# A change to a kernel

A Trainium2 kernel in raw Bass. Each change is traced through the code before it is run; then its result is given, and at the end why.

## The inputs

From the reference program:

~~~python
D_MODEL = 1024
BATCH = 1
SEQ = 512
DEPTH = 1
GRID_W = 64
CTX_LEN = 256
EPS = 1e-6
N_MOD = 6
SSD_EXPAND = 2
D_SSD = SSD_EXPAND * D_MODEL
SSD_HEADDIM = 64
SSD_HEADS = D_SSD // SSD_HEADDIM
SSD_GROUPS = 4
SSD_HPG = SSD_HEADS // SSD_GROUPS
SSD_STATE = 128
SSD_CONV = 3
SSD_CHUNK = 128
D_BC = SSD_GROUPS * SSD_STATE
D_XBC = D_SSD + 2 * D_BC
DT_MIN = 1e-3
DT_MAX = 1e-1
ATT_HEADS = 16
ATT_KV_HEADS = 4
ATT_GROUP = ATT_HEADS // ATT_KV_HEADS
ATT_HEADDIM = 64
WINDOW = 128
ATT_BLOCK = 128
D_Q = ATT_HEADS * ATT_HEADDIM
D_KV = ATT_KV_HEADS * ATT_HEADDIM
ROPE_BASE = 10000.0
D_FF = 2816
FFN_CONV = 3
N_BRANCH = 2
Z0 = 0
XBC0 = Z0 + D_SSD
DT0 = XBC0 + D_XBC
Q0 = DT0 + 2 * SSD_HEADS
K0 = Q0 + D_Q
V0 = K0 + D_KV
G0 = V0 + D_KV
D_IN = G0 + N_BRANCH * D_MODEL
DEPTH_2 = 4
N_MIXERS = 3
N_SGU_LAYERS = (DEPTH_2 + 2) // 3
N_RWKV_LAYERS = (DEPTH_2 + 1) // 3
N_MLA_LAYERS = DEPTH_2 // 3
RMS_EPS = 1e-6
SGU_WIDTH = 2 * D_MODEL
SGU_CHUNK = 128
SGU_GROUPS = 8
MLA_ROPE = 64
def setup_inputs(seed=0):
    out = dict(first_inputs(seed))
    for name, value in second_inputs(seed + 1).items():
        if name != "x":
            out[name + "_2"] = value
    return out
def setup_inputs(seed=0):
    import zlib
    import numpy as np
    out = dict(_drawn_inputs(seed))
    spreads = {}
    factors = {'ctx': 3.501,
     'b_mod': 4.769,
     'norm1_g': 3.985,
     'norm2_g': 3.273,
     'ssd_conv_b': 8.0,
     'ssd_d': 26.944,
     'ssd_norm_g': 6.044,
     'att_sink': 8.0,
     'ffn_conv_b': 8.0,
     'ctx_2': 4.617,
     'c_ctx_2': 2.815,
     'sgu_gain_2': 8.0,
     'sgu_b_s_2': 8.0,
     'rwkv_w_lora1_2': 4.47,
     'rwkv_w_lora2_2': 4.64,
     'rwkv_a0_2': 8.0,
     'rwkv_k_k_2': 8.0,
     'rwkv_k_a_2': 8.0,
     'rwkv_ln_gain_2': 8.0,
     'rwkv_ln_bias_2': 8.0,
     'mla_q_norm_2': 8.0,
     'mla_kv_norm_2': 8.0,
     'mla_w_uq_2': 3.778,
     'mla_qk_gain_q_2': 8.0,
     'mla_qk_gain_k_2': 8.0}
    for name, (base, spread) in spreads.items():
        noise = np.random.default_rng([zlib.crc32(name.encode()), seed]).standard_normal(out[name].shape)
        drawn = base * np.exp(spread * noise) if base else spread * noise
        out[name] = __import__('jax').numpy.asarray(drawn.astype(out[name].dtype))
    for name, factor in factors.items():
        out[name] = (out[name] * factor).astype(out[name].dtype)
    return out
~~~

## The kernel

This version passes the check below. Parts that the changes do not touch are left out, as marked.

~~~python
from contextlib import ExitStack
import concourse.bass as bass
import numpy as np
from concourse import mybir
from concourse.alu_op_type import AluOpType as ALU
F32 = mybir.dt.float32
ACT = mybir.ActivationFunctionType
AX = mybir.AxisListType
P = 128
D = 1024
KD = D // P
TL, TC = 512, 256
# ... lines 13 to 32 left out
CH = 64
BLK = 32
NBLK = 2 * T // CH
NC = T // CH
LORA = 64
MH, NOPE, ROPE, VD = 16, 128, 64, 128
# ... lines 39 to 81 left out
    row, col = (t // GRID_W).astype(np.float32), (t % GRID_W).astype(np.float32)
# ... lines 83 to 87 left out
        half, lo = f % 32, f % 32 < 16
# ... lines 89 to 116 left out
def prepare(inp):
    g = {n: np.asarray(v) for n, v in inp.items()}
    rows = lambda v: np.broadcast_to(v.reshape(1, -1), (P, v.size))
    half = lambda v: np.concatenate([v, v]).reshape(P, 1)
# ... lines 121 to 169 left out
    two = lambda a: np.concatenate([a, a], 0).astype(np.float32)
# ... lines 171 to 175 left out
def prepare2(g, a, ktile):
# ... lines 177 to 187 left out
    both = lambda w: tiles(np.concatenate([w[0], w[1]], 1))
# ... lines 189 to 200 left out
    both = lambda w: np.concatenate([w[0::2], w[1::2]], 3).reshape(MH // 2, P, -1)
    heads = np.zeros((MH, P, Mla.WORDS), np.float32)
# ... lines 203 to 213 left out
        self.psum = ctx.enter_context(nc.psum_tensor("psum", [P, 8, 512], F32))
# ... lines 215 to 243 left out
    def bank(self, b, n=512, at=0):
        return self.psum[:, b, at:at + n]
# ... lines 246 to 265 left out
        self.chip, self.dram, self.n, self.words = chip, chip.dram[name], n, words
# ... lines 267 to 288 left out
    last = None
    for n, (w, x) in enumerate(pairs):
        last = nc.tensor.matmul(out, w, x, start=(n == 0), stop=(n == len(pairs) - 1))
# ... lines 292 to 300 left out
        self.chip, self.nc = chip, chip.nc
# ... lines 302 to 318 left out
        for at, name in ((A_VEC, "vec"), (A_CONST, "const"), (A_XL, "x_in"), (A_XC, "ctx1_in")):
# ... lines 320 to 349 left out
class Modulation(Stage):
    def __init__(self, chip, weights, n, conds, bias, out_at):
# ... lines 352 to 356 left out
        self.rows = chip.view(A_WORK, n, 512)[0:2]
        self.cond_ready, self.copied, self.turned = (chip.sem(weights + s) for s in ("_cond", "_copied", "_turned"))
    def sync(self, sp):
        self.w.load(sp)
    def scalar(self, act):
# ... lines 362 to 365 left out
        def body(i, u):
            self.w.summed(act, i, u)
            a.activation(one(self.rows, 2 * i + u), self.chip.bank(u)[0:2], ACT.Copy).then_inc(self.copied, 1)
        pairs(act, self.n, body)
    def tensor(self, pe):
# ... lines 371 to 382 left out
        last.then_inc(self.turned, 1)
    def vector(self, dve):
        dve.wait_ge(self.turned, 1)
# ... lines 386 to 388 left out
class SideModulation:
# ... lines 390 to 395 left out
        self.chip, self.nc = chip, chip.nc
        self.slot = [chip.view(SIDE + b * D, D) for b in range(self.SLOTS)]
        self.rows = chip.view(SIDE + self.SLOTS * D, 3, D)
        self.banks = chip.psum[:, 6:8].rearrange("p b w -> p (b w)")
        self.sums = chip.view(A_SIDE, self.SLOTS, 2)
# ... lines 401 to 404 left out
    def rows_of(self, pool):
        pool.dma_start(self.rows.rearrange("p c k -> p (c k)"), self.chip.dram["cond_rows"]).then_inc(self.rows_in, 16)
    def silu(self, act, host):
        act.wait_ge(self.rows_in, 16 * host + 16)
        self.nc.scalar.activation(self.rows, self.rows, ACT.Silu).then_inc(self.rows_ready, 1)
# ... lines 410 to 424 left out
        before = len(steps[0]) if u == 1 else 0
        earlier = before if kinds[0] == kind else 0
# ... lines 427 to 451 left out
class Norm(Stage):
# ... lines 453 to 458 left out
        at = self.work
# ... lines 460 to 464 left out
    def scalar(self, act):
# ... lines 466 to 472 left out
        done = 0
        for job, n, squares, rms, inv, factor, k, t in self.places():
            if job.get("shift") is not None:
                for i in range(k):
                    act.wait_ge(self.scaled, done + i + 1)
                    a.activation(job["out"][:, i], job["out"][:, i], ACT.Identity, bias=job["shift"][:, i:i + 1])
            done += k
    def tensor(self, pe):
        done = 0
        for job, n, squares, rms, inv, factor, k, t in self.places():
            for i in range(k):
                pe.wait_ge(self.squared, done + i + 1)
# ... lines 485 to 630 left out
class SsdStates(Stage):
# ... lines 632 to 638 left out
        self.state = [chip.view(SSDW + d * D_SSD, 4, 512) for d in range(2)]
# ... lines 640 to 652 left out
    def sync(self, sp):
        def body(i, d, c, n):
            sp.wait_ge(self.updated, 4 * n + 4)
            sp.dma_start(self.chip.dram["states"][bass.ds(n, 1)].rearrange("o p w -> (o p) w"),
                         self.state[d].rearrange("p g w -> p (g w)")).then_inc(self.stored, 16)
        self.passes(sp, body)
        sp.wait_ge(self.stored, 16 * 2 * self.STEPS + 16)
    def scalar(self, act):
        a = self.nc.scalar
        def body(i, d, c, n):
# ... lines 663 to 666 left out
            act.wait_ge(self.turned, 5 * n + 5)
# ... lines 668 to 678 left out
    def tensor(self, pe):
        t = self.nc.tensor
        ident = self.chip.const("ident")
        def body(i, d, c, n):
# ... lines 683 to 687 left out
            for m in range(20):
# ... lines 689 to 691 left out
                if m % 4 == 3:
                    last.then_inc(self.turned, 1)
# ... lines 694 to 698 left out
    def vector(self, dve):
# ... lines 700 to 702 left out
        def body(i, d, c, n):
# ... lines 704 to 708 left out
            for g in range(GROUPS):
                dve.wait_ge(self.turned, 5 * n + g + 1)
# ... lines 711 to 713 left out
            for g in range(GROUPS):
                dve.wait_ge(self.shrunk, 4 * n + g + 1)
                dve.wait_ge(self.summed, 4 * n + g + 1)
                v.tensor_tensor(self.state[d][:, g], self.state[d][:, g], self.chip.bank(g), ALU.add).then_inc(self.updated, 1)
        dve.sem_inc(self.stored, 16)
        self.passes(dve, body)
class SsdOutput(Stage):
# ... lines 721 to 726 left out
        self.state = [chip.view(SSDW + (1 + d) * D_SSD, D_SSD) for d in range(2)]
        at = SSDW + 3 * D_SSD
# ... lines 729 to 778 left out
    def tensor(self, pe):
        t = self.nc.tensor
        c = self.chip
        for i in range(0, 4):
            meet(pe, self.met, i)
            pe.wait_ge(self.x_staged, i + 1)
            for m in range(16):
# ... lines 786 to 788 left out
                if m % 4 == 3:
                    last.then_inc(self.turned, 1)
# ... lines 791 to 826 left out
    def vector(self, dve):
# ... lines 828 to 830 left out
        for i in range(0, 4):
# ... lines 832 to 834 left out
            for g in range(GROUPS):
                dve.wait_ge(self.turned, 4 * i + g + 1)
# ... lines 837 to 846 left out
            def out(q):
                dve.wait_ge(self.multiplied, 16 * i + 2 * q + 2)
                for m in range(2):
                    tile = 2 * q + m
                    last = v.scalar_tensor_tensor(self.xbc[:, tile, bass.ds(i * P + 2 * P, P)], self.chunk[:, tile],
                                                  c.vec("ssd_d", tile, 1), self.y_bank(q, m), ALU.mult, ALU.add)
                last.then_inc(self.evac, 1)
# ... lines 854 to 914 left out
class Attention(Stage):
# ... lines 916 to 920 left out
        at = ATT + KD * TL
# ... lines 922 to 957 left out
    def tensor(self, pe):
# ... lines 959 to 998 left out
        for g in range(KV):
            scores(g, 0, range(4))
            pe.drain().then_inc(self.w.used(g % 2), 1)
            for n in range(4):
# ... lines 1003 to 1009 left out
                done = sum([4, 5, 5, 4][:n])
                for j, tile in enumerate(self.key_tiles(n)):
# ... lines 1012 to 1016 left out
                    last.then_inc(self.turned, 1)
# ... lines 1018 to 1023 left out
                for j, tile in enumerate(self.key_tiles(n)):
                    pe.wait_ge(self.pt_out, self.PT_PER * g + done + j + 1)
# ... lines 1026 to 1030 left out
    def scalar(self, act):
# ... lines 1032 to 1050 left out
        for g in range(KV):
            context(g, 0, range(4))
            for n in range(4):
# ... lines 1054 to 1064 left out
                done = sum([4, 5, 5, 4][:n])
                for j in range(len(self.key_tiles(n))):
                    act.wait_ge(self.turned, self.PT_PER * g + done + j + 1)
                    a.activation(self.pt[:, j], c.bank(4 + (done + j) % 2), ACT.Copy).then_inc(self.pt_out, 1)
# ... lines 1069 to 1077 left out
    def vector(self, dve):
        v, c = self.nc.vector, self.chip
        dve.wait_ge(self.tables_in, 32)
        def rotate(g):
            for n in range(3):
                to = self.k[:, TC:T] if n == 0 else self.q[n - 1]
# ... lines 1084 to 1087 left out
                v.tensor_tensor(to, to, self.raw[n], ALU.add).then_inc(self.rotated, 1)
# ... lines 1089 to 1105 left out
        def out(g, n):
            dve.wait_ge(self.summed, 4 * g + n + 1)
            v.tensor_copy(self.y[:, 2 * g:2 * g + 2, P * n:P * n + P], c.bank(6, 2 * P).rearrange("p (m q) -> p m q", q=P)
                          ).then_inc(self.out, 1)
# ... lines 1110 to 1138 left out
        at = ATT + KD * TL
# ... lines 1140 to 1183 left out
    def __init__(self, chip, name, kt, y, gate, y_ctx=None, gate_ctx=None):
# ... lines 1185 to 1227 left out
        self.half = self.kt // 2
# ... lines 1229 to 1235 left out
        at = 0
# ... lines 1237 to 1314 left out
        at = FFN_G + KF * TL
# ... lines 1316 to 1468 left out
        self.sums = chip.view(A_SMALL, 4, nt)
# ... lines 1470 to 1507 left out
class SguMix(Stage):
# ... lines 1509 to 1516 left out
        at = SGU_V + KG * T
# ... lines 1518 to 1524 left out
        self.sums = chip.view(A_SMALL, 4, nt)
# ... lines 1526 to 1590 left out
    def vector(self, dve):
        v = self.nc.vector
        v.tensor_reduce(self.total, self.sums.rearrange("p c t -> p t c"), AX.X, ALU.add).then_inc(self.totalled, 1)
# ... lines 1594 to 1616 left out
class SguMixSeven(Stage):
# ... lines 1618 to 1626 left out
        at = SGU_V + KG * T
# ... lines 1628 to 1637 left out
        self.sums = chip.view(A_SMALL, 4, 4)
# ... lines 1639 to 1711 left out
    def vector(self, dve):
# ... lines 1713 to 1732 left out
        v.tensor_reduce(self.total, self.sums.rearrange("p c t -> p t c"), AX.X, ALU.add).then_inc(self.totalled, 1)
# ... lines 1734 to 1769 left out
def sgu_layer(chip, layer, j, nt, side=None):
# ... lines 1771 to 1808 left out
class Mla(Stage):
    WORDS = 8 * NOPE + 6 * 2 * ROPE + 2 * 2 * VD
    def __init__(self, chip):
# ... lines 1812 to 1816 left out
        at = MLAW
# ... lines 1818 to 1829 left out
        self.kr = [chip.view(x + T, T) for x in k_at]
# ... lines 1831 to 1843 left out
        (self.tables_in, self.shared, self.raw_q, self.q_squared, self.q_copied, self.q_joined, self.raw_k, self.k_squared,
         self.k_copied, self.k_joined, self.values_out, self.ssq_q, self.ssq_k, self.rooted_q, self.rooted_k, self.scaled,
         self.inverted, self.keyed, self.turned, self.rotated, self.scored, self.peaked, self.exped, self.normed,
         self.p_turned, self.pt_out, self.summed, self.out) = (
            chip.sem("mla_" + n) for n in (
                "tables_in shared raw_q q_squared q_copied q_joined raw_k k_squared k_copied k_joined values_out ssq_q ssq_k "
                "rooted_q rooted_k scaled inverted keyed turned rotated scored peaked exped normed p_turned pt_out summed "
                "out").split())
    def rows(self, h):
        return slice(ROPE * (h % 2), ROPE * (h % 2) + ROPE)
# ... lines 1854 to 1863 left out
    def tensor(self, pe):
# ... lines 1865 to 1910 left out
        def swap(i):
            pe.wait_ge(self.q_copied, 2 * i + 1)
            pe.wait_ge(self.rooted_q, 1 if i == 0 else 2 * i)
            t.matmul(c.bank(7), self.swap, self.qr[i % 2], start=True, stop=True).then_inc(self.turned, 1)
        def turn(h, n):
# ... lines 1916 to 1918 left out
            for m in range(NT):
                last = t.transpose(c.bank(4 + m // 4, P, P * (m % 4)), self.p[n % 2][:, P * m:P * m + P], c.const("ident"))
# ... lines 1921 to 1923 left out
        t.matmul(c.bank(7), self.swap, self.k_rope[:, 0:TL], start=True, stop=True).then_inc(self.turned, 1)
# ... lines 1925 to 1929 left out
        swap(0)
        for h in range(MH):
            u, i, ahead = h % 2, h // 2, h + 2 < MH
            met = min(h + 2, MH)
            if h + 1 < MH:
                rest(h + 1)
            pe.wait_ge(self.q_copied, met)
            pe.wait_ge(self.rotated, i + 2)
            pe.wait_ge(self.keyed, h + 1)
            r = self.rows(h)
            for n in range(4):
                if n == 1:
                    pe.wait_ge(self.k_copied, met)
                if n >= 2:
                    pe.wait_ge(self.exped, 4 * h + n - 1)
                q = slice(P * n, P * n + P)
                s = self.s_bank(n)
                for a, w, rot in ((0, TL, self.q_rot[i % 2]), (TL, TC, self.qr[i % 2])):
                    t.matmul(s[:, a:a + w], self.qn[u][:, q], self.kn[u][:, a:a + w], start=True, stop=False)
                    last = t.matmul(s[:, a:a + w], rot[r, q], self.kr[u][r, a:a + w], start=False, stop=True)
                last.then_inc(self.scored, 1)
                if n == 1:
                    pe.wait_ge(self.rooted_k, met)
                if n >= 1:
                    turn(h, n - 1)
            if ahead:
                pe.wait_ge(self.exped, 4 * h + 3)
                queries(h + 2)
# ... lines 1958 to 2032 left out
    def gpsimd(self, pool):
        g = self.nc.gpsimd
        pool.wait_ge(self.shared, 1)
        for h in range(MH):
            r = self.rows(h)
# ... lines 2038 to 2041 left out
    def vector(self, dve):
# ... lines 2043 to 2051 left out
        def keys(h):
            u, r = h % 2, self.rows(h)
            v.scalar_tensor_tensor(self.kn[u], self.kn[u], c.vec("gk_nope"), self.ik, ALU.mult, ALU.mult)
            v.tensor_tensor(self.kr[u][r], k[r], self.ik[r], ALU.mult).then_inc(self.keyed, 1)
        def rotate(i):
            dve.wait_ge(self.turned, i + 2)
            q_rot = self.q_rot[i % 2]
            v.tensor_tensor(q_rot, c.bank(7), self.sin, ALU.mult)
            v.tensor_tensor(self.half_turn, self.qr[i % 2], self.cos, ALU.mult)
            dve.drain()
            v.tensor_tensor(q_rot, q_rot, self.half_turn, ALU.add).then_inc(self.rotated, 1)
        dve.wait_ge(self.tables_in, 16)
        v.tensor_tensor(self.sq_rope, k, k, ALU.mult)
        dve.drain()
        v.tensor_scalar(k, k, c.vec("gk_rope"), None, ALU.mult).then_inc(self.shared, 1)
        dve.wait_ge(self.turned, 1)
        v.tensor_tensor(self.half_turn, c.bank(7), self.sin, ALU.mult)
        v.tensor_tensor(k[:, 0:TL], k[:, 0:TL], self.cos, ALU.mult)
        dve.drain()
# ... lines 2071 to 2128 left out
    both = [(h_lat, TL, 0), (h_ctx, TC, TL)]
# ... lines 2130 to 2142 left out
BATCH = 4
BATCHES = NC // BATCH
# ... lines 2145 to 2157 left out
        at = RWKV
# ... lines 2159 to 2163 left out
        at = A_W + 2 * D
        self.a_sums = {n: chip.view(at + i * self.HALF * P, self.HALF, P) for i, n in enumerate(StrassenResidual.A_SUMS)}
        at = A_W + WSLOT + 2 * D
# ... lines 2167 to 2186 left out
    def bank(self, i):
        return self.chip.bank(i, self.WIDTH)
# ... lines 2189 to 2207 left out
        for h, at, n in self.parts:
# ... lines 2209 to 2213 left out
        for h, at, n in self.parts:
# ... lines 2215 to 2335 left out
class RwkvTerms(Stage):
# ... lines 2337 to 2340 left out
        at = RWKV
        self.starts, self.strict, at = chip.view(at, T), chip.view(at + T, BLK), at + T + BLK
# ... lines 2343 to 2350 left out
        row = lambda n: chip.view(at + n * T, T)
# ... lines 2352 to 2357 left out
        at = A_HL + TERMS * T
        self.rrk, self.products = row(0), row(1)
        at += 2 * T
        self.slice = [chip.view(at + u * 2 * P, 2, P) for u in range(2)]
        assert at + 4 * P <= A_W
        at = A_W + self.w.slot(0) * WSLOT + self.w.words
        self.blocks, at = chip.view(at, NBLK, BLK), at + NBLK * BLK
        self.inverse, self.inverse_t, at = *(chip.view(at + i * BLK * BLK, BLK * BLK)[0:4 * NBLK] for i in range(2)), at + 2 * BLK * BLK
# ... lines 2366 to 2388 left out
    def each(self, eng, first, step, last):
        first(0, 0, 0)
        for i in range(0, KD // 2 - 1):
            for u in range(2):
                step(2 * i + u, u, i, True)
        step(KD - 2, 0, KD // 2 - 1, False)
        last(KD - 1, 1, KD // 2 - 1)
    def sync(self, sp):
        d = self.chip.dram
        sp.wait_ge(self.chip.stage_done, 4 * self.index)
        sp.dma_start(self.starts_strict, d["scan_const"][:, 0:T + BLK]).then_inc(self.starts_in, 16)
# ... lines 2400 to 2402 left out
        def store(m, u, i):
            to = d["terms"][3 * m:3 * m + 3]
            width = BATCH * TERMS * CH
            flat = [o.rearrange("p c n e -> p (c n e)").rearrange("p (b w) -> p b w", w=width) for o in self.out[u]]
            sp.wait_ge(self.done, m + 2)
# ... lines 2408 to 2412 left out
            sp.dma_start(to[:, :, 0].rearrange("b p w -> p b w"), flat[0]).then_inc(self.stored[u], 16)
            for b, chunks in enumerate((0, 2, 1)):
                sp.dma_start(to[b, :, 1], flat[1][:, chunks]).then_inc(self.stored[u], 16)
# ... lines 2416 to 2418 left out
        sp.dma_start(self.chip.view(self.masks_at, len(SCAN_MASKS) * CH), d["scan_const"][:, T + BLK:]).then_inc(self.masks_in, 16)
# ... lines 2420 to 2433 left out
    def store_blocks(self, sp, m):
        blocks = self.chip.dram["blocks"][m].rearrange("(q k) (i c) -> q i k c", q=4, c=BLK)
        for q in range(4):
            sp.dma_start(blocks[q], self.blocks[BLK * q:BLK * q + BLK]).then_inc(self.blocks_stored, 16)
    def gpsimd(self, pool):
# ... lines 2439 to 2442 left out
        def cut(m, u):
            g.tensor_copy(self.slice[u].rearrange("p q e -> p (q e)"), one(lora2, m)).then_inc(self.sliced, 1)
# ... lines 2445 to 2465 left out
        for m in range(KD - 1):
# ... lines 2467 to 2474 left out
            if 2 <= m <= 5:
                substitute(pool, g, self.inverse, self.inverse_products, 8 * (m - 2) + 1, min(8 * (m - 1) + 1, BLK - 1))
# ... lines 2477 to 2482 left out
    def tensor(self, pe):
# ... lines 2484 to 2488 left out
        def lora(m, u):
            pe.wait_ge(self.sliced, m + 1)
            for q in range(2):
                for d in range(2):
# ... lines 2493 to 2496 left out
                    hs = slice(LORA * d, LORA * d + LORA)
                    halves(self.lora_bank(q, d), self.slice[u][hs, q], self.mids[hs, q]).then_inc(self.lora, 1)
        def norm(m):
            pe.wait_ge(self.squared, m + 1)
            pe.wait_ge(self.done, m + 1)
# ... lines 2502 to 2510 left out
        def blocks(m, u):
            pe.wait_ge(self.done, m + 2)
            pe.sem_inc(self.pe_waited, 1)
            for d, (row, col) in enumerate(((0, 2), (2, 0))):
                o = self.out[u][d]
                for c in range(NC):
                    for r in range(2):
                        for h in range(2):
                            hs, rows, cols = slice(CH * h, CH * h + CH), CH * h + BLK * r, BLK * (NC * d + c)
                            b = slice(BLK * r, BLK * r + BLK)
                            last = t.matmul(self.wide(3)[rows:rows + BLK, cols:cols + BLK], o[hs, c, row, b], o[hs, c, col, b], start=True, stop=True)
            last.then_inc(self.block_sums, 1)
        def step(m, u, i, more):
            first(m + 1, 1 - u, i)
            pe.wait_ge(self.activated, 4 * m + 7)
            pe.sem_inc(self.pe_waited, 1)
            blocks(m, u)
        self.w.landed(pe, 0, 0)
        self.each(pe, first, step, lambda m, u, i: blocks(m, u))
        pe.drain().then_inc(self.w.used(0), 1)
    def scalar(self, act):
# ... lines 2532 to 2536 left out
        def factors(m, u, i):
# ... lines 2538 to 2544 left out
            act.wait_ge(self.done, m + 1)
# ... lines 2546 to 2554 left out
        def terms(m, u, i):
            act.wait_ge(self.stored[u], self.STORED * i + self.STORED)
            by_chunk = lambda x: x.rearrange("p (c e) -> p c e", e=CH)
            for d in range(2):
# ... lines 2559 to 2563 left out
                whole = ci[:, :, CH - 1] if d == 0 else ci[:, :, 0]
# ... lines 2565 to 2568 left out
        def step(m, u, i, more):
            terms(m, u, i)
            factors(m + 1, 1 - u, i + u)
        self.each(act, factors, step, terms)
    def vector(self, dve):
        v = self.nc.vector
        by_chunk = lambda x: x.rearrange("p (c e) -> p c e", e=CH)
        dve.sem_inc(self.done, 1)
        dve.wait_ge(self.starts_in, 16)
        def factors(m, u, i):
            dve.wait_ge(self.loaded[u], 16 * i + 16)
            v.tensor_scalar(self.kk_raw, self.x[u][:, 1], self.chip.vec_at("k_k", m), None, ALU.mult).then_inc(self.raw_done, 1)
            for d in range(2):
# ... lines 2582 to 2586 left out
                else:
                    ci = by_chunk(self.ci[d])
                    v.tensor_tensor(by_chunk(self.ce[d]), ci[:, :, CH - 1:CH].broadcast_to([P, NC, CH]), ci, ALU.subtract)
# ... lines 2590 to 2596 left out
        def terms(m, u, i):
# ... lines 2598 to 2610 left out
            dve.drain().then_inc(self.done, 1)
        def blocks(m, u, i):
            dve.wait_ge(self.blocks_stored, self.BLOCKS_STORED * m + self.BLOCKS_STORED)
            dve.wait_ge(self.block_sums, m + 1)
            v.tensor_tensor(self.blocks, self.wide(3).rearrange("p (k c) -> p k c", c=BLK), across(self.strict, NBLK), ALU.mult
                            ).then_inc(self.blocks_out, 1)
        def step(m, u, i, more):
            terms(m, u, i)
            factors(m + 1, 1 - u, i + u)
            blocks(m, u, i)
# ... lines 2621 to 2625 left out
        self.each(dve, factors, step, last)
Y_RWKV = A_HL
HEAD = [slice(CH * h, CH * h + CH) for h in range(2)]
PARTS = 5
LOAD = 2 * BATCH * TERMS * CH // PARTS
class RwkvScan(Stage):
    def __init__(self, chip, before):
        super().__init__(chip)
        self.before = before
        self.masks_at = before.masks_at
        at = RWKV + T + BLK + 8 * T
        self.terms = before.scan_terms + [chip.view(at, 2 * BATCH * TERMS * CH)]
        at += 2 * BATCH * TERMS * CH
        single = lambda i: [chip.view(at + (2 * i + d) * BATCH * CH, BATCH, CH) for d in range(2)]
        self.qa, self.a = (single(i) for i in range(2))
        self.v = [single(i) for i in range(2, 2 + BATCHES)]
        at += (4 + 2 * BATCHES) * BATCH * CH
        double = lambda i: [chip.view(at + (2 * i + d) * BATCH * 2 * CH, BATCH, 2, CH) for d in range(2)]
        self.p_lg, self.mb_b, self.mg_g, self.w, self.nh_h = (double(i) for i in range(5))
        at += 10 * BATCH * 2 * CH
        narrow = lambda i: [chip.view(at + (2 * i + d) * BATCH * BLK, BATCH, BLK) for d in range(2)]
        self.lbt, self.z = narrow(0), narrow(1)
        at += 4 * BATCH * BLK
        self.state = [chip.view(at + 2 * d * CH, 2, CH) for d in range(2)]
        at += 4 * CH
        self.t = [chip.view(at + u * NBLK * BLK, NBLK, BLK) for u in range(2)]
        at += 2 * NBLK * BLK
        self.tt = [chip.view(at + u * NBLK * CH, NBLK, CH) for u in range(2)]
        at += 2 * NBLK * CH
        row = lambda: chip.view(at, T)
        self.bonus, at = row(), at + T
        self.gate, at = row(), at + T
        self.squares, at = row(), at + T
        self.inv, at = row(), at + T
        assert at <= self.masks_at, at
        assert D + 2 * BLK * BLK <= WSLOT
        block = lambda u, i: chip.view(A_W + u * WSLOT + D + i * BLK * BLK, BLK * BLK)[0:4 * NBLK]
        self.x, self.xt = ([block(u, i) for u in range(2)] for i in range(2))
        self.y = chip.view(Y_RWKV, KD * NC, CH)
# ... lines 2665 to 2672 left out
        (self.sums, self.evacuated, self.copied, self.token_sums, self.tokens_out, self.z_sums, self.z_out, self.tt_sums, self.tt_out,
         self.w_sums, self.w_out, self.corrected, self.a_ready,
         self.state_ready, self.state_sums, self.y_sums, self.y_added, self.made) = (
            [chip.sem(f"scan{d}_{n}") for d in range(2)] for n in (
                "sums evacuated copied token_sums tokens_out z_sums z_out tt_sums tt_out w_sums w_out corrected a_ready "
                "state_ready state_sums y_sums y_added made").split())
    def mask(self, name):
        return across(self.chip.view(self.masks_at + SCAN_MASKS.index(name) * CH, CH), BATCH)
# ... lines 2681 to 2686 left out
    def source(self, pos, d):
        return self.terms[pos].rearrange("p (d c n e) -> p d c n e", d=2, n=TERMS, e=CH)[:, d]
    def of_pass(self, x, m, pos, d):
        first = NC * d + self.CHUNK[pos][d]
        return x[m % 2][:, first:first + BATCH]
    def bank(self, d, b):
        return self.chip.bank(3 * d + b)
    def slots(self, d, b, n):
        return self.chip.bank(3 * d + b, BATCH * n * CH).rearrange("p (c n e) -> p c n e", n=n, e=CH)
    def half(self, d, b, i):
        return self.chip.bank(3 * d + b, BATCH * CH, BATCH * CH * i).rearrange("p (c e) -> p c e", e=CH)
    def narrow(self, d, b):
        return self.chip.bank(3 * d + b, BATCH * BLK).rearrange("p (c e) -> p c e", e=BLK)
    def rows(self, h, half):
        return slice(CH * h + BLK * half, CH * h + BLK * half + BLK)
    def cols(self, half):
        return slice(BLK * half, BLK * half + BLK)
    def row(self, m):
        return self.chip.view(Y_RWKV, KD, T)[:, m]
    def row_half(self, i):
        return slice(T // 2 * i, T // 2 * i + T // 2)
    def row_sum(self, i):
        return self.chip.bank(3 * i + 1, T // 2)
    def y_sum(self, s, d):
        return self.chip.bank(6, CH, BATCH * CH * d + CH * self.step(s, d))
    def new(self, s, d):
        return self.chip.bank(7, CH, CH * d)
    def step(self, s, d):
        return s if d == 0 else BATCH - 1 - s
    INVERSE_IN = 12 * 16
    def sync(self, sp):
        d, b4 = self.chip.dram, self.before
        sp.wait_ge(self.chip.stage_done, 4 * self.index)
        def terms(m, b):
            sp.wait_ge(self.taken, 3 * m + b + 1)
            sp.wait_ge(b4.stored[m % 2], b4.STORED * (m // 2) + 2 * b4.STORED)
            src = d["terms"][3 * m + b].rearrange("p d w -> p (d w)")
            for part in range(PARTS):
                w = slice(part * LOAD, part * LOAD + LOAD)
# ... lines 2726 to 2728 left out
        def inverse(m):
# ... lines 2730 to 2736 left out
                sp.wait_ge(self.inverse_ready, m)
                sp.dma_start(d["inverse"][m, 0], self.x[u]).then_inc(self.inverse_stored, 16)
                sp.dma_start(d["inverse"][m, 1], self.xt[u]).then_inc(self.inverse_stored, 16)
                sp.wait_ge(self.inverse_stored, 32 * m)
            back = [d["inverse"][m, i].rearrange("(q k) (i c) -> q i k c", q=4, c=BLK) for i in range(2)]
            for way in range(2):
                chunks = slice(NC * way, NC * way + NC)
                for q in range(4):
                    to = slice(BLK * q, BLK * q + BLK)
                    if q % 2 == way:
                        sp.dma_start(self.t[u][to, chunks], back[way][q, :, chunks]).then_inc(self.inverse_in[u], 16)
                    sp.dma_start(self.tt[u][to, chunks, self.cols(q % 2)], back[1 - way][q, :, chunks]).then_inc(self.inverse_in[u], 16)
        def blocks(m):
            sp.wait_ge(b4.blocks_stored, b4.BLOCKS_STORED * m + 2 * b4.BLOCKS_STORED)
            sp.dma_start(self.x[m % 2], d["blocks"][m]).then_inc(self.blocks_in[m % 2], 16)
        inverse(0)
        for u in range(2):
# ... lines 2754 to 2767 left out
    def gpsimd(self, pool):
# ... lines 2769 to 2774 left out
        products = self.chip.view(A_W + D + 2 * BLK * BLK, BLK * BLK)
# ... lines 2776 to 2791 left out
        for m in range(1, KD):
            x = self.x[m % 2]
            pool.wait_ge(self.blocks_in[m % 2], 16 * ((m + 1) // 2))
            g.memset(x[:, 0:BLK * BLK:BLK + 1], 1.0)
            substitute(pool, g, x, products, 1, BLK - 1)
# ... lines 2797 to 2799 left out
                output(m - 3)
        for m in range(KD - 3, KD):
            output(m)
    def tensor(self, pe):
        t = self.nc.tensor
        wait = pe.wait_ge
        wait(self.masks_in, 16)
        ident = self.chip.view(self.masks_at + SCAN_MASKS.index("ident64") * CH, CH)
        def heads(out, lhs, rhs, start=True, stop=True):
            for hs in HEAD:
                last = t.matmul(out[hs], lhs[hs], rhs[hs], start=start, stop=stop)
            return last
        def each(out, lhs, rhs):
            for s in range(BATCH):
                last = heads(out(s), lhs(s), rhs(s))
            return last
        flat = lambda x: lambda s: x[:, s].rearrange("p n e -> p (n e)")
        at = lambda x: lambda s: x[:, s]
        id64 = lambda s: ident
        def make(n, m, pos, past):
            if n == 0:
                wait(self.before.first_terms, 16)
            else:
                wait(self.ready, n)
            for d in range(2):
                x = self.source(pos, d)
                term = lambda i: lambda s: x[:, s, i]
                if past:
                    wait(self.w_out[d], n)
                each(at(self.half(d, 1, 0)), term(0), term(3))
                each(at(self.half(d, 1, 1)), term(3), term(1)).then_inc(self.sums[d], 1)
            for d in range(2):
                x = self.source(pos, d)
                pq = lambda s: x[:, s, 0:2].rearrange("p n e -> p (n e)")
                term = lambda i: lambda s: x[:, s, i]
                wait(self.made[d], n + 1)
                each(flat(self.slots(d, 0, 2)), term(2), pq).then_inc(self.sums[d], 1)
                each(at(self.half(d, 2, 0)), term(0), id64)
                each(at(self.half(d, 2, 1)), term(4), id64).then_inc(self.sums[d], 1)
            if past:
                step(*past, 0)
            for d in range(2):
                x = self.source(pos, d)
                term = lambda i: lambda s: x[:, s, i]
                wait(self.evacuated[d], 2 * n + 2)
                each(at(self.half(d, 0, 0)), term(2), id64)
                each(at(self.half(d, 0, 1)), term(3), id64).then_inc(self.token_sums[d], 1)
            if past:
                step(*past, 1)
            if pos == 0:
                wait(self.inverse_in[m % 2], self.INVERSE_IN * (m // 2) + self.INVERSE_IN)
            inverse = [[self.of_pass(x, m, pos, d) for d in range(2)] for x in (self.t, self.tt)]
            for d in range(2):
                wait(self.evacuated[d], 2 * n + 1)
            for s in range(BATCH):
                for h in range(2):
                    for d in range(2):
                        rows = self.rows(h, d)
                        last = t.matmul(self.narrow(d, 1)[self.rows(h, 1 - d), s], self.lbt[d][rows, s], inverse[0][d][rows, s], start=True, stop=True)
                        if (s, h) == (BATCH - 1, 1):
                            last.then_inc(self.z_sums[d], 1)
            if past:
                step(*past, 2)
            for d in range(2):
                wait(self.z_out[d], n + 1)
                wait(self.copied[d], n + 1)
            for s in range(BATCH):
                for h in range(2):
                    for d in range(2):
                        rows = self.rows(h, 1 - d)
                        last = t.matmul(self.narrow(d, 2)[self.rows(h, d), s], self.z[d][rows, s], inverse[1][d][rows, s, self.cols(1 - d)], start=True, stop=True)
                        if (s, h) == (BATCH - 1, 1):
                            last.then_inc(self.tt_sums[d], 1)
            if m > 0 and pos == 1:
                mean(m - 1)
            if m > 0 and pos == 2:
                variance(m - 1)
            if past:
                step(*past, 3)
            if m > 0 and pos == 1:
                wait(self.centred, m)
            if m > 0 and pos == 2:
                wait(self.rooted, m)
            for d in range(2):
                wait(self.tt_out[d], n + 1)
                each(flat(self.slots(d, 1, 2)), at(inverse[1][d]), flat(self.p_lg[d])).then_inc(self.w_sums[d], 1)
            for d in range(2):
                wait(self.tokens_out[d], n + 1)
                wait(self.w_out[d], n + 1)
                each(flat(self.slots(d, 2, 2)), lambda s: self.w[d][:, s, 1], flat(self.mb_b[d])).then_inc(self.corrected[d], 1)
                each(flat(self.slots(d, 0, 2)), lambda s: self.w[d][:, s, 0], flat(self.mb_b[d])).then_inc(self.corrected[d], 1)
        def sums(x):
            for i in range(2):
                last = t.matmul(self.row_sum(i), self.chip.const("pair_ones"), x[:, self.row_half(i)], start=True, stop=True)
            return last
        def mean(m):
            for d in range(2):
                wait(self.y_added[d], 3 * m + 4)
            sums(self.row(m)).then_inc(self.mean_sum, 1)
        def variance(m):
            wait(self.squared, m + 1)
            sums(self.squares).then_inc(self.var_sum, 1)
        def step(n, m, pos, s):
            v = self.v[pos]
            if s == 0:
                for d in range(2):
                    wait(self.y_added[d], n + 1)
                    wait(self.a_ready[d], 2 * n + 2)
            for d in range(2):
                wait(self.state_ready[d], 13 * m + 4 * pos + s + 1)
            for d in range(2):
                c = self.step(s, d)
                heads(self.new(s, d), self.nh_h[d][:, c, 1], v[d][:, c], stop=False)
                heads(self.new(s, d), self.a[d][:, c], self.state[d][:, s % 2], start=False).then_inc(self.state_sums[d], 1)
            for d in range(2):
                c = self.step(s, d)
                heads(self.y_sum(s, d), v[d][:, c], self.nh_h[d][:, c, 0], stop=False)
                heads(self.y_sum(s, d), self.state[d][:, s % 2], self.qa[d][:, c], start=False).then_inc(self.y_sums[d], 1)
        def alone(*past):
            for s in range(BATCH):
                step(*past, s)
            mean(KD - 1)
            variance(KD - 1)
        self.passes(make, alone)
    def scalar(self, act):
        a = self.nc.scalar
        copy = lambda to, of: a.activation(to, of, ACT.Copy)
        def make(n, m, pos, past):
            v = self.v[pos]
            for d in range(2):
                act.wait_ge(self.sums[d], 3 * n + 3)
                copy(self.p_lg[d][:, :, 0], self.half(d, 2, 0))
                copy(v[d], self.half(d, 2, 1)).then_inc(self.copied[d], 1)
            for d in range(2):
                act.wait_ge(self.token_sums[d], n + 1)
                copy(self.mb_b[d][:, :, 1], self.half(d, 0, 0))
# ... lines 2936 to 2939 left out
            for d in range(2):
                act.wait_ge(self.tt_sums[d], n + 1)
                for h in range(2):
                    rows = self.rows(h, d)
                    last = copy(self.of_pass(self.tt, m, pos, d)[rows, :, self.cols(1 - d)], self.narrow(d, 2)[rows])
                last.then_inc(self.tt_out[d], 1)
            if m > 0 and pos == 1:
                squares(m - 1)
            if m > 0 and pos == 2:
                roots(m - 1)
            for d in range(2):
                act.wait_ge(self.w_sums[d], n + 1)
                copy(self.w[d], self.slots(d, 1, 2)).then_inc(self.w_out[d], 1)
# ... lines 2953 to 2960 left out
        def alone(n, m, pos):
# ... lines 2962 to 2964 left out
    def vector(self, dve):
        v = self.nc.vector
        add, mult, sub = ALU.add, ALU.mult, ALU.subtract
# ... lines 2968 to 2970 left out
        for d in range(2):
            dve.sem_inc(self.y_added[d], 1)
            dve.sem_inc(self.made[d], 1)
        dve.wait_ge(self.masks_in, 16)
        after, before = ("lo", "up"), ("up", "lo")
        def make(n, m, pos, past):
            if past:
                begin(*past)
            for d in range(2):
                dve.wait_ge(self.sums[d], 3 * n + 1)
                v.tensor_tensor(self.p_lg[d][:, :, 1], self.half(d, 1, 0), self.mask(after[d]), mult)
                v.tensor_tensor(self.mg_g[d][:, :, 0], self.half(d, 1, 1), self.mask(before[d] + "_diag"), mult)
            for d in range(2):
                dve.wait_ge(self.sums[d], 3 * n + 2)
                lbt = self.slots(d, 0, 2)
                v.tensor_scalar(self.lbt[d], lbt[:, :, 0, self.cols(1 - d)], -1.0, None, mult).then_inc(self.evacuated[d], 1)
                v.tensor_tensor(self.mb_b[d][:, :, 0], lbt[:, :, 1], self.mask(before[d] + "_diag"), mult).then_inc(self.evacuated[d], 1)
            for s in range(BATCH):
                if past:
                    step(*past, s)
                if s == 2 and m > 0 and pos == 1:
                    centre(m - 1)
            if m > 0 and pos == 2:
                dve.wait_ge(self.rooted, m)
                reciprocal(0)
            if m > 1 and pos == 0:
                reciprocal(1)
            if m > 1 and pos == 1:
                scale(m - 2)
            for d in range(2):
                x = self.source(pos, d)
                c1, c2 = self.slots(d, 0, 2), self.slots(d, 2, 2)
                dve.wait_ge(self.tokens_out[d], n + 1)
                dve.wait_ge(self.corrected[d], 2 * n + 1)
                v.tensor_tensor(self.nh_h[d], self.mg_g[d], c2, sub).then_inc(self.a_ready[d], 1)
                dve.wait_ge(self.corrected[d], 2 * n + 2)
                v.tensor_tensor(self.qa[d], x[:, :, 1], c1[:, :, 0], sub)
# ... lines 3008 to 3011 left out
        def begin(n, m, pos):
            if pos == 0:
                for d in range(2):
                    v.memset(self.state[d][:, 0], 0.0)
                    dve.drain().then_inc(self.state_ready[d], 1)
        def step(n, m, pos, s):
            dve.drain()
            for d in range(2):
                dve.wait_ge(self.state_sums[d], 4 * n + s + 1)
            for d in range(2):
                at = m * (2 * NC) + NC * d + self.step(s, d) + self.CHUNK[pos][d]
                v.tensor_scalar(self.state[d][:, 1 - s % 2], self.new(s, d), self.decays[:, at:at + 1], None, mult
                                ).then_inc(self.state_ready[d], 1)
            if s + 1 == BATCH:
                if n == 0:
                    dve.wait_ge(self.zeroed, 1)
                for d in range(2):
                    dve.wait_ge(self.y_sums[d], 4 * n + 4)
                for d in range(2):
                    y = self.y[:, m * NC + self.CHUNK[pos][d]:m * NC + self.CHUNK[pos][d] + BATCH]
                    v.tensor_tensor(y, y, self.chip.bank(6, BATCH * CH, BATCH * CH * d).rearrange("p (c e) -> p c e", e=CH), add).then_inc(self.y_added[d], 1)
                    dve.drain()
        def centre(m):
            y = self.row(m)
            dve.wait_ge(self.mean_sum, m + 1)
            for i in range(2):
                half = y[:, self.row_half(i)]
                last = v.scalar_tensor_tensor(half, self.row_sum(i), -1.0 / RW, half, mult, add)
            last.then_inc(self.centred, 1)
# ... lines 3041 to 3049 left out
        def alone(n, m, pos):
            begin(n, m, pos)
            reciprocal(1)
            for s in range(BATCH):
                step(n, m, pos, s)
# ... lines 3055 to 3070 left out
        chip = Chip(nc, dram, ctx)
# ... lines 3072 to 3102 left out
SCRATCH = {"states": (2 * SsdStates.STEPS, P, D_SSD), "rkvz": (4 * KD, P, T), "bonus": (KD, P, T),
           "terms": (KD * BATCHES, P, 2, BATCH * TERMS * CH), "blocks": (KD, 4 * NBLK, BLK * BLK),
           "inverse": (KD, 2, 4 * NBLK, BLK * BLK)}
# ... lines 3106 to 3123 left out
~~~

## The check

Each version is built for the chip and then run in the instruction-level simulator with its race detector on. The run must end, and the outputs must be finite and agree with the reference within bounds. A version can fail by a data race, a semaphore race, a deadlock, NaN or inf, wrong values, a read of memory that it has not written, or a refusal by the build. The simulator fills memory that was never written with NaN and refuses most reads of bytes that still belong to an earlier tile.

## Change 1, to the kernel above

~~~diff
--- before.py
+++ after.py
@@ -2708,9 +2708,9 @@
     def row_sum(self, i):
         return self.chip.bank(3 * i + 1, T // 2)
     def y_sum(self, s, d):
-        return self.chip.bank(6, CH, BATCH * CH * d + CH * self.step(s, d))
+        return self.chip.bank(6 + d, CH, CH * self.step(s, d))
     def new(self, s, d):
-        return self.chip.bank(7, CH, CH * d)
+        return self.chip.bank(6 + d, CH, BATCH * CH)
     def step(self, s, d):
         return s if d == 0 else BATCH - 1 - s
     INVERSE_IN = 12 * 16
@@ -2742,7 +2742,8 @@
             for way in range(2):
                 chunks = slice(NC * way, NC * way + NC)
                 for q in range(4):
-                    to = slice(BLK * q, BLK * q + BLK)
+                    at = q ^ 2 * way
+                    to = slice(BLK * at, BLK * at + BLK)
                     if q % 2 == way:
                         sp.dma_start(self.t[u][to, chunks], back[way][q, :, chunks]).then_inc(self.inverse_in[u], 16)
                     sp.dma_start(self.tt[u][to, chunks, self.cols(q % 2)], back[1 - way][q, :, chunks]).then_inc(self.inverse_in[u], 16)
@@ -2805,45 +2806,49 @@
         wait = pe.wait_ge
         wait(self.masks_in, 16)
         ident = self.chip.view(self.masks_at + SCAN_MASKS.index("ident64") * CH, CH)
-        def heads(out, lhs, rhs, start=True, stop=True):
-            for hs in HEAD:
-                last = t.matmul(out[hs], lhs[hs], rhs[hs], start=start, stop=stop)
+        def heads(out, lhs, rhs, turned=0, start=True, stop=True):
+            for h in range(2):
+                rows = HEAD[h]
+                last = t.matmul(out[HEAD[h ^ turned]], lhs[rows], rhs[rows], start=start, stop=stop)
             return last
         def each(out, lhs, rhs):
             for s in range(BATCH):
                 last = heads(out(s), lhs(s), rhs(s))
             return last
+        def corners(out, lhs, rhs, done=None):
+            for s in range(BATCH):
+                last = [heads(out(d)(s), lhs(d)(s), rhs(d)(s), turned=d) for d in range(2)]
+            if done is not None:
+                for d in range(2):
+                    last[d].then_inc(done[d], 1)
         flat = lambda x: lambda s: x[:, s].rearrange("p n e -> p (n e)")
         at = lambda x: lambda s: x[:, s]
-        id64 = lambda s: ident
+        id64 = lambda d: lambda s: ident
         def make(n, m, pos, past):
             if n == 0:
                 wait(self.before.first_terms, 16)
             else:
                 wait(self.ready, n)
+            x = [self.source(pos, d) for d in range(2)]
+            term = lambda i: lambda d: lambda s: x[d][:, s, i]
+            half = lambda b, i: lambda d: at(self.half(d, b, i))
+            pq = lambda d: lambda s: x[d][:, s, 0:2].rearrange("p n e -> p (n e)")
+            if past:
+                for d in range(2):
+                    wait(self.w_out[d], n)
+            corners(half(1, 0), term(0), term(3))
+            corners(half(1, 1), term(3), term(1), self.sums)
             for d in range(2):
-                x = self.source(pos, d)
-                term = lambda i: lambda s: x[:, s, i]
-                if past:
-                    wait(self.w_out[d], n)
-                each(at(self.half(d, 1, 0)), term(0), term(3))
-                each(at(self.half(d, 1, 1)), term(3), term(1)).then_inc(self.sums[d], 1)
-            for d in range(2):
-                x = self.source(pos, d)
-                pq = lambda s: x[:, s, 0:2].rearrange("p n e -> p (n e)")
-                term = lambda i: lambda s: x[:, s, i]
                 wait(self.made[d], n + 1)
-                each(flat(self.slots(d, 0, 2)), term(2), pq).then_inc(self.sums[d], 1)
-                each(at(self.half(d, 2, 0)), term(0), id64)
-                each(at(self.half(d, 2, 1)), term(4), id64).then_inc(self.sums[d], 1)
+            corners(lambda d: flat(self.slots(d, 0, 2)), term(2), pq, self.sums)
+            corners(half(2, 0), term(0), id64)
+            corners(half(2, 1), term(4), id64, self.sums)
             if past:
                 step(*past, 0)
             for d in range(2):
-                x = self.source(pos, d)
-                term = lambda i: lambda s: x[:, s, i]
                 wait(self.evacuated[d], 2 * n + 2)
-                each(at(self.half(d, 0, 0)), term(2), id64)
-                each(at(self.half(d, 0, 1)), term(3), id64).then_inc(self.token_sums[d], 1)
+            corners(half(0, 0), term(2), id64)
+            corners(half(0, 1), term(3), id64, self.token_sums)
             if past:
                 step(*past, 1)
             if pos == 0:
@@ -2887,7 +2892,7 @@
                 wait(self.tokens_out[d], n + 1)
                 wait(self.w_out[d], n + 1)
                 each(flat(self.slots(d, 2, 2)), lambda s: self.w[d][:, s, 1], flat(self.mb_b[d])).then_inc(self.corrected[d], 1)
-                each(flat(self.slots(d, 0, 2)), lambda s: self.w[d][:, s, 0], flat(self.mb_b[d])).then_inc(self.corrected[d], 1)
+            corners(lambda d: flat(self.slots(d, 0, 2)), lambda d: lambda s: self.w[d][:, s, 0], lambda d: flat(self.mb_b[d]), self.corrected)
         def sums(x):
             for i in range(2):
                 last = t.matmul(self.row_sum(i), self.chip.const("pair_ones"), x[:, self.row_half(i)], start=True, stop=True)
@@ -2907,14 +2912,15 @@
                     wait(self.a_ready[d], 2 * n + 2)
             for d in range(2):
                 wait(self.state_ready[d], 13 * m + 4 * pos + s + 1)
+            c = [self.step(s, d) for d in range(2)]
             for d in range(2):
-                c = self.step(s, d)
-                heads(self.new(s, d), self.nh_h[d][:, c, 1], v[d][:, c], stop=False)
-                heads(self.new(s, d), self.a[d][:, c], self.state[d][:, s % 2], start=False).then_inc(self.state_sums[d], 1)
+                heads(self.new(s, d), self.nh_h[d][:, c[d], 1], v[d][:, c[d]], turned=d, stop=False)
             for d in range(2):
-                c = self.step(s, d)
-                heads(self.y_sum(s, d), v[d][:, c], self.nh_h[d][:, c, 0], stop=False)
-                heads(self.y_sum(s, d), self.state[d][:, s % 2], self.qa[d][:, c], start=False).then_inc(self.y_sums[d], 1)
+                heads(self.new(s, d), self.a[d][:, c[d]], self.state[d][:, s % 2], start=False).then_inc(self.state_sums[d], 1)
+            for d in range(2):
+                heads(self.y_sum(s, d), v[d][:, c[d]], self.nh_h[d][:, c[d], 0], turned=d, stop=False)
+            for d in range(2):
+                heads(self.y_sum(s, d), self.state[d][:, s % 2], self.qa[d][:, c[d]], start=False).then_inc(self.y_sums[d], 1)
         def alone(*past):
             for s in range(BATCH):
                 step(*past, s)
@@ -3029,7 +3035,7 @@
                     dve.wait_ge(self.y_sums[d], 4 * n + 4)
                 for d in range(2):
                     y = self.y[:, m * NC + self.CHUNK[pos][d]:m * NC + self.CHUNK[pos][d] + BATCH]
-                    v.tensor_tensor(y, y, self.chip.bank(6, BATCH * CH, BATCH * CH * d).rearrange("p (c e) -> p c e", e=CH), add).then_inc(self.y_added[d], 1)
+                    v.tensor_tensor(y, y, self.chip.bank(6 + d, BATCH * CH).rearrange("p (c e) -> p c e", e=CH), add).then_inc(self.y_added[d], 1)
                     dve.drain()
         def centre(m):
             y = self.row(m)
~~~

### Trace

1. Hunks in order.
 - `y_sum` moves from bank 6 (both directions) to bank `6 + d`, columns 64·step. `new` moves from bank 7 to bank `6 + d`, columns 256..319.
 - `inverse` in `sync`: the destination quadrant becomes `q ^ 2 * way`, for `t` and `tt`.
 - `heads` gains `turned`; `corners` is added; `id64` takes a direction.
 - `make` on TensorE: term products, transposes and token products go through `corners`. They touch banks 0..2 (d=0) and 3..5 (d=1), with `sums` and `token_sums`.
 - The second `corrected` product goes through `corners`.
 - `step`: four loops over d, with turned first products; `state_sums` and `y_sums`.
 - VectorE reads y from bank `6 + d`, columns 0..255.

2. Is the turned layout consistent for d=1? `out[HEAD[h ^ turned]]` sends head 0 from partitions 0..63 to 64..127.
 - `half(1,0)` and `half(1,1)` are turned, so `p_lg[1][:, :, 1]` and `mg_g[1][:, :, 0]` are turned.
 - `slots(1,0,2)` is turned, so `lbt[1]` and `mb_b[1][:, :, 0]` are turned.
 - `half(1,2,0)`, `half(1,2,1)` and `half(1,0,0)` are turned, so `p_lg[1][:, :, 0]`, `v[1]` and `mb_b[1][:, :, 1]` are turned.
 - All operands derived from products share the turned layout at this point.

3. Do the inverse blocks meet that layout? Python reads `q ^ 2 * way` as `q ^ (2*way)`. For way=1, q = 0,1,2,3 goes to 2,3,0,1. Head q//2 is swapped and the parity q%2 is kept. `self.t` is written when `q % 2 == way`, which lands on quadrants 3 and 1. The z product reads `rows(h, 1)`, partitions 32..63 and 96..127, exactly those quadrants. There are still 12 DMAs: 2 + 4 per way, twice. This matches `INVERSE_IN = 12 * 16`, so the semaphore target holds.

4. Do the unturned products keep heads paired?
 - z uses `lbt[1]` and `t`, both turned. The second product uses `z` and `tt`, both turned. ScalarE copies rows into `tt` at the same partitions.
 - `w` is an unturned product of turned operands, hence turned.
 - `slots(1,2,2)` stays turned and is subtracted from the turned `mg_g[1]`, giving turned `nh_h[1]`.
 - The second corrected product is turned back, so `c1` is in normal order and joins the normal `x[:, :, 1]` in `qa`.
 - In `step`, `nh_h[1]` and `v[1]` are both turned and `turned=d` restores the order. `a`, `state` and `qa` are used unturned, fitting normal order.
 - The lines that form `a` (3008 to 3011) are left out. The printed algebra gives no wrong pairing.

5. Are the increments of `corners` right? `last` is overwritten for each s and holds, after s=3, the last matmul of each direction. In pass n, `sums[d]` rises once after `half(1,1)`, once after `slots(0)` and once after `half(2,1)`: 3n+1, 3n+2, 3n+3, the values waited for. `corrected[d]` rises to 2n+1 in the loop and 2n+2 in `corners`. `token_sums[d]` reaches n+1. The Trainium skill's TensorE page states that matmuls complete in program order, so each increment covers the earlier ones.

6. Could the grouping of waits close a cycle? Both `w_out[d] >= n` waits concern the previous pass, as do the `made` waits, whose first value is given by `dve.sem_inc(self.made[d], 1)`. VectorE first needs `sums[d] >= 3n+1`, incremented before the `made` wait. In `step`, `state_sums` needs at s=0 `y_added` and `a_ready`, which VectorE raises before its `begin` for that pass, and at each s `state_ready` for that s, which VectorE gives at `begin` or in its preceding step. At n=0, s=0 the target is 1, given by the first memset's drain. No cycle appears.

7. Do accumulation flags survive with `new` and `y_sum` in one bank? TensorE order in bank 6 is: `new` start at columns 256..319, `new` accumulate, `y_sum` start at 64·s, `y_sum` accumulate. The start of y clears bits over the bank in its quadrants, but the `new` group has already ended. Clearing leaves data intact, so earlier y columns stay. For d=1, the turned start writes 64..127 then 0..63, and both halves are set before either accumulates. Values stay right.

8. Who else uses banks 6 and 7 meanwhile? VectorE's `step` waits for both `state_sums[d] >= 4n+s+1`, then runs `v.tensor_scalar(self.state[d][:, 1 - s % 2], self.new(s, d), ...)`. That reads bank 6, columns 256..319, then bank 7, same columns, over all 128 partitions.

9. Is TensorE held off those banks then? After the `new` accumulation that increments `state_sums[1]`, the next TensorE lines are `heads(self.y_sum(s, d), v[d][:, c[d]], ..., turned=d, stop=False)`. No wait stands between.
 - n=0, s=0: both `state_sums` become 1. TensorE goes directly to writing bank 6 columns 0..63 and bank 7 columns 192..255. VectorE, released by the same value, reads columns 256..319 of bank 6 and then 7.
 - Middle, n=10, s=2: both reach 43. TensorE writes y at columns 128..191 of bank 6 and 64..127 of bank 7 beside the same read.
 - Last, n=23, s=3: both reach 96, with the same pair; no later step exists.

10. Does some indirect edge order this pair? `state_ready` is raised by VectorE's read, but TensorE waits for its new value only at s+1, after all y matmuls of s. The `y_sums` wait in VectorE comes at s=3 after the read of `new` has been issued. The `y_added` wait guards the next pass's s=0. None lies between the read of `new(s, d)` and the writes of `y_sum(s, d)`.

11. Do disjoint columns help? The Trainium skill's PSUM page says a TensorE write and a VectorE read in one bank and quadrant collide even at disjoint columns, without arbitration, and asks for guards by bank. Before the change the read was in bank 7 while TensorE wrote bank 6. That separation is gone for both directions and all four quadrants.

12. Other banks: VectorE's `lbt` reads bank 3d while TensorE writes bank 3d+2; bank 3d is rewritten only after `evacuated >= 2n+2`. The read of `c2` (bank 3d+2) stands beside writes to bank 3d. The y addition waits for both `y_sums`, and TensorE returns after both `y_added`. These are ordered by bank.

13. Weighing: layout, DMA counts, semaphore values and flags hold. The unordered pair in steps 8 to 11 occurs in every step from the first, with both engines released at the same moment. The forecast is a PSUM bank conflict between VectorE's read of `new` and TensorE's writes of `y_sum`. The remaining doubt is whether the detector counts disjoint columns of one bank.

Verdict before the run: it fails with a data race (chance of passing: 22 in 100).

### Result

The version failed with a data race.

~~~text
PsumBankConflict: PSUM bank conflict (core 0): PE WRITE(psum) and the earlier PE WRITE(psum) both use PSUM bank 7, partitions 0-31, and nothing orders them: the earlier instruction is PE instruction #6420 and engine PE is only synchronized with PE instructions through #6336. PSUM collision: two Tensor Engine matmuls from different row tiles (stationary operands at SBUF partitions 64 and 0, tiling mode 64x64) write the same PSUM bank quadrant (partitions 0-63 and 0-63) without ordering. The PE array runs different row tiles of one tiling mode concurrently; on trn2 this is NRT error 1004 (PSUM_COLLISION) at 4 or more fp32 columns per matmul and silently wrong sums at 1-2 columns.
Prior Instruction I-9601 :  PE Matmult out=[dt.float32@psum_set+3840:[[4096, 64], [1, 64]]] in=[dt.float32@sbuf_set+3442338:[[53200, 64], [1, 64]], dt.float32@sbuf_set+3448482:[[53200, 64], [1, 64]]] start_tensor_calc=True stop_tensor_calc=False tile_size=(64, 64) tile_position=(64, 0) 
Current Instruction I-9604 :  PE Matmult out=[dt.float32@psum_set+3840:[[4096, 64], [1, 64]]] in=[dt.float32@sbuf_set+44386:[[53200, 64], [1, 64]], dt.float32@sbuf_set+37026:[[53200, 64], [1, 64]]] start_tensor_calc=False stop_tensor_calc=True tile_size=(64, 64) tile_position=(0, 0) 
~~~

## Trying a fix

Two TensorE writes collide in bank 7, partitions 0-63. Offset 3840 is 7·512+256, hence `new(s, 1)`. I-9601, the earlier write, is head 1 of the product with `turned=d`, from partition 64. I-9604 is head 0 of the unturned accumulation, from partition 0. Only queue order separates them; #6336 precedes #6420 by 84, the 80 matmuls of this pass plus the first four of `step`. The `turned=d` line set it off. The same slip recurs from unturned `new` to turned `y_sum`, inside `y_sum`, and from `y_sum` to the next `new`. Each crossing needs completion. Drains keep the turned layout; separate banks could not accumulate one sum. Steps 8 to 11 also hold: a `state_ready` wait must put VectorE's read before `y_sum`, and orders that crossing too.

~~~diff
--- before.py
+++ after.py
@@ -2914,10 +2914,15 @@
                 wait(self.state_ready[d], 13 * m + 4 * pos + s + 1)
             c = [self.step(s, d) for d in range(2)]
+            pe.drain()
             for d in range(2):
                 heads(self.new(s, d), self.nh_h[d][:, c[d], 1], v[d][:, c[d]], turned=d, stop=False)
+            pe.drain()
             for d in range(2):
                 heads(self.new(s, d), self.a[d][:, c[d]], self.state[d][:, s % 2], start=False).then_inc(self.state_sums[d], 1)
             for d in range(2):
+                wait(self.state_ready[d], 13 * m + 4 * pos + s + 2)
+            for d in range(2):
                 heads(self.y_sum(s, d), v[d][:, c[d]], self.nh_h[d][:, c[d], 0], turned=d, stop=False)
+            pe.drain()
             for d in range(2):
                 heads(self.y_sum(s, d), self.state[d][:, s % 2], self.qa[d][:, c[d]], start=False).then_inc(self.y_sums[d], 1)
~~~

Three drains and one wait order all four crossings of row tiles in bank 7, and the wait also clears VectorE's read before `y_sum`. Its highest target per m is 13m+13, one memset plus twelve updates. VectorE raises it before it waits for `y_sums`, so no cycle forms. The first risk is that the detector may not accept a TensorE drain as ordering; the second is a hidden layout error in the left-out lines that form `a`. A pass is more likely. Chance of passing: 76 in 100.

The patched version passed the check.

The run confirms that the detector accepts the drains as order and that the layout, with the left-out lines for `a`, gives right values; it was not run on a chip. The patch cures the fault and keeps `corners`. At s=0 the first drain is surplus, since `y_added` orders the crossing. The `y_sum` products no longer overlap VectorE's update. No run tested a drain or the `state_ready` wait alone.

## Why change 1 failed

The rule comes from the message and the PSUM page of the Trainium skill: row tiles of one tiling mode may run at once, and software must order their writes to one bank and quadrant. Before the change `out[hs], lhs[hs], rhs[hs]` fed each output half from its own row tile. VectorE's read is under the bank rule, and `new` had bank 7 to itself. A chip can be harmed: error 1004 was measured at 4 or more fp32 columns, and these have 64.

The trace in hindsight. The outcome was forecast by another cause: steps 8 to 11 blame VectorE's read beside TensorE's writes, while the message names two TensorE writes. Step 7 passed that very pair: "both halves are set before either accumulates. Values stay right" takes queue order for enough. Step 13's "flags hold" rests on it. Step 5 stands, but completion in program order does not keep row tiles from colliding in a bank, and no step compared the stationary start partitions of two writers. Step 4 rested on the left-out lines for `a`; the pass bears its layout out. The VectorE pair is a second fault by the bank rule, which no message showed; the patched version orders it by the `state_ready` wait. Step 13's doubt about disjoint columns stays open for the detector.

To carry over. When matmuls on part of the array are redirected to other output partitions, list for each PSUM bank and quadrant the stationary start partition of every writer, and wherever it changes between row tiles of one tiling mode, require a drain or a wait that covers the completion of the earlier write, also inside one accumulation group.
